# A change to a kernel

A Trainium2 kernel in raw Bass. Each change is traced through the code before it is run; then its result is given, and at the end why.

## The inputs

From the reference program:

~~~python
D_MODEL = 1024
BATCH = 1
SEQ = 512
DEPTH = 1
DEC_BATCH = 1
DEC_SEQ = 1024
PAST_LEN = 128
H_RET = 8
DK_RET = 64
DV_RET = 64
RET_CHUNK = 128
H_MLA = 4
MLA_Q_RANK = 256
MLA_KV_RANK = 128
MLA_NOPE = 128
MLA_ROPE = 64
MLA_V = 128
Q_BLOCK = 128
ROPE_BASE = 10000.0
D_MIX = H_RET * DV_RET + H_MLA * MLA_V
D_IN = 2 * H_RET * DK_RET + 2 * H_RET * DV_RET + MLA_Q_RANK + MLA_KV_RANK + MLA_ROPE
N_GROUPS = 4
EXPERTS_PER_GROUP = 8
N_EXPERTS = N_GROUPS * EXPERTS_PER_GROUP
TOP_K = 2
D_EXPERT = 512
MOE_BLOCK = 128
EPS = 1e-6
kernel_name = 'hymba_retnet_mla_hmoe_encoder'
_drawn_inputs = setup_inputs
def setup_inputs(seed: int = 0) -> dict:
    key = jax.random.key(seed)
    ks = jax.random.split(key, 20)
    f32 = jnp.float32
    nrm = lambda k, shape, scale: jax.random.normal(k, shape, f32) * scale
    base_decay = -(5.0 + jnp.arange(H_RET, dtype=f32)) * math.log(2.0)
    return {
        'x_prompt': nrm(ks[0], (BATCH, SEQ, D_MODEL), 1.0),
        'x_sample': nrm(ks[1], (DEC_BATCH, DEC_SEQ, D_MODEL), 1.0),
        'g_mix': 1.0 + nrm(ks[2], (DEPTH, D_MODEL), 0.01),
        'w_in': nrm(ks[3], (DEPTH, D_MODEL, D_IN), D_MODEL ** -0.5),
        'ret_log_decay': base_decay[None, None, :] + nrm(ks[4], (DEPTH, 2, H_RET), 0.1),
        'ret_gn_g': 1.0 + nrm(ks[5], (DEPTH, H_RET * DV_RET), 0.01),
        'mla_q_norm_g': 1.0 + nrm(ks[6], (DEPTH, MLA_Q_RANK), 0.01),
        'w_q_up': nrm(ks[7], (DEPTH, MLA_Q_RANK, H_MLA * (MLA_NOPE + MLA_ROPE)), MLA_Q_RANK ** -0.5),
        'mla_kv_norm_g': 1.0 + nrm(ks[8], (DEPTH, MLA_KV_RANK), 0.01),
        'w_kv_up': nrm(ks[9], (DEPTH, MLA_KV_RANK, H_MLA * (MLA_NOPE + MLA_V)), MLA_KV_RANK ** -0.5),
        'w_out': nrm(ks[10], (DEPTH, D_MIX, D_MODEL), D_MIX ** -0.5),
        'g_ffn': 1.0 + nrm(ks[11], (DEPTH, D_MODEL), 0.01),
        'w_router_group': nrm(ks[12], (DEPTH, D_MODEL, N_GROUPS), D_MODEL ** -0.5),
        'w_router_expert': nrm(ks[13], (DEPTH, D_MODEL, N_EXPERTS), D_MODEL ** -0.5),
        'w_exp_gate': nrm(ks[14], (DEPTH, N_EXPERTS, D_MODEL, D_EXPERT), D_MODEL ** -0.5),
        'w_exp_up': nrm(ks[15], (DEPTH, N_EXPERTS, D_MODEL, D_EXPERT), D_MODEL ** -0.5),
        'w_exp_down': nrm(ks[16], (DEPTH, N_EXPERTS, D_EXPERT, D_MODEL), D_EXPERT ** -0.5),
        'g_final': 1.0 + nrm(ks[17], (D_MODEL,), 0.01),
    }
def setup_inputs(seed=0):
    import zlib
    import numpy as np
    out = dict(_drawn_inputs(seed))
    spreads = {}
    factors = {'g_mix': 3.03,
     'ret_gn_g': 5.763,
     'mla_q_norm_g': 8.0,
     'mla_kv_norm_g': 7.256,
     'g_ffn': 3.097,
     'g_final': 5.744}
    for name, (base, spread) in spreads.items():
        noise = np.random.default_rng([zlib.crc32(name.encode()), seed]).standard_normal(out[name].shape)
        drawn = base * np.exp(spread * noise) if base else spread * noise
        out[name] = __import__('jax').numpy.asarray(drawn.astype(out[name].dtype))
    for name, factor in factors.items():
        out[name] = (out[name] * factor).astype(out[name].dtype)
    return out
~~~

## The kernel

This version passes the check below. Parts that the changes do not touch are left out, as marked.

~~~python
from contextlib import ExitStack
import numpy as np
import concourse.bass as bass
from concourse import mybir
F32 = mybir.dt.float32
F32R = mybir.dt.float32r
BF16 = mybir.dt.bfloat16
I32 = mybir.dt.int32
U32 = mybir.dt.uint32
ALU = mybir.AluOpType
ACT = mybir.ActivationFunctionType
AX = mybir.AxisListType
P = 128
D = 1024
KD = D // P
SEQS = ((0, 4), (4, 8))
TILES = 12
TOK = TILES * P
HR, DR = 8, 64
RW = HR * DR
HM, NOPE, ROPE, VD = 4, 128, 64, 128
QRANK, KVRANK = 256, 128
CW = QRANK + KVRANK + ROPE
# ... lines 24 to 26 left out
M_W = 1536
W_QN, W_KT, W_VT, W_QR, W_CAT = 0, 1024, 1536, 2048, 2560
class Steps:
    def __init__(self, eng, sem, per):
        self.eng, self.sem, self.per, self.base, self.n = eng, sem, per, 0, 0
# ... lines 32 to 44 left out
    for half in (0, 1):
        body(0, half, False)
    with eng.Fori(1, tiles // 2 - 1) as r:
        for half in (0, 1):
            body(r, half, False)
    for half in (0, 1):
        body(tiles // 2 - 1, half, half == 1)
def settle_waits(eng, tick):
    eng.sem_inc(tick, 1)
def three_passes(pe, out, st_hi, st_lo, mv_hi, mv_lo, first, last):
    pe.matmul(out, st_hi, mv_hi, start=first, stop=False)
    pe.matmul(out, st_hi, mv_lo, start=False, stop=False)
    return pe.matmul(out, st_lo, mv_hi, start=False, stop=last)
# ... lines 58 to 64 left out
def phase_sem(nc, sems, name):
    sems.append(nc.alloc_semaphore(name))
    return sems[-1]
def phase_project(nc, x_all, w_in, g_mix, g_q, g_kv, rope, ident_d, log_decay, gn_g, dist_d, index_d, span_d, mid, mixT, w_cat, absorb, shared):
    with ExitStack() as ctx:
        def sb(name, shape, dt=F32):
            return ctx.enter_context(nc.sbuf_tensor("a_" + name, shape, dt))
# ... lines 72 to 75 left out
        NST = 6
# ... lines 77 to 82 left out
        late = sb("late", [P, NST, 512])
# ... lines 84 to 95 left out
        ident = sb("ident", [P, P])
        g_col, eps = sb("g_col", [P, KD]), sb("eps", [P, 1])
        index, rate, wk = sb("index", [P, 4]), sb("rate", [P, 2, HR]), sb("wk", [P, 2, HR])
        rate2, dec = sb("rate2", [P, HR]), sb("dec", [P, HR])
        ssq, root, rstd = sb("ssq", [P, N]), sb("root", [P, N]), sb("rstd", [P, N])
# ... lines 101 to 106 left out
        gate = [late[:, i] for i in range(2)]
# ... lines 108 to 110 left out
        junk = early[:, 0:512].bitcast(BF16)
# ... lines 112 to 130 left out
        s_sq, s_root, s_rstd = sem("sq"), sem("root"), sem("rstd")
# ... lines 132 to 138 left out
        s_ps, s_sc, s_o, s_osq, s_var, s_ort, s_rs, s_nrm = (
            sem(n) for n in ("ps", "sc", "o", "osq", "var", "ort", "rs", "nrm"))
# ... lines 141 to 149 left out
        for first, tiles in SEQS:
# ... lines 151 to 572 left out
        def _(dve):
# ... lines 574 to 584 left out
            def invert(t):
                one = slice(t, t + 1)
# ... lines 587 to 597 left out
            def rotate(n, src):
# ... lines 599 to 601 left out
                one = rstd[:, t:t + 1]
# ... lines 603 to 632 left out
            def scan(t, part):
# ... lines 634 to 636 left out
                for i in due:
                    _, rows, a, b = scan_steps[i]
# ... lines 639 to 692 left out
            def latent(t):
# ... lines 694 to 697 left out
                one = rstd[:, t:t + 1]
# ... lines 699 to 714 left out
                both = c_tok[:, CW - DR:CW + DR].rearrange("p (a d) -> p a d", a=2)
# ... lines 716 to 795 left out
def out_piece(shared, table, k, c):
    first = table[k][c] * 512
    return shared[:, first:first + 512]
def phase_latent(nc, mid, w_cat, w_out, rope, ident_d, mixT, absorb, shared):
    SCALE = float(NOPE + ROPE) ** -0.5
    with ExitStack() as ctx:
        def sb(name, shape, dt=F32):
            return ctx.enter_context(nc.sbuf_tensor("c_" + name, shape, dt))
# ... lines 804 to 806 left out
        ident = sb("ident", [P, P])
        angles = sb("angles", [P, TILES, 2, DR])
        work, late = sb("work", [P, 4096]), sb("late", [P, 3, 512])
# ... lines 810 to 813 left out
        v_hi, v_lo = sb("v_hi", [P, TILES, P], F32R), sb("v_lo", [P, TILES, P], F32R)
# ... lines 815 to 817 left out
        pT3_hi, pT3_lo = sb("pT_hi", [P, 8, 512], F32R), sb("pT_lo", [P, 8, 512], F32R)
# ... lines 819 to 829 left out
        pt = ctx.enter_context(nc.psum_tensor("c_pt", [P, 1024], F32))
        po = ctx.enter_context(nc.psum_tensor("c_po", [P, 512], F32))
# ... lines 832 to 845 left out
        s_pt, s_phi, s_plo = sem("pt"), sem("phi"), sem("plo")
        s_o, s_oev, s_ost = sem("o"), sem("oev"), [sem("ost0"), sem("ost1")]
        groups = [(0, h, 0) for h in range(HM)] + [(1, h, b) for h in range(HM) for b in (1, 2)]
        NG_ = len(groups)
        units = [(s, h, b, j) for s, h, b in groups for j in range(4)]
        NU = len(units)
        halves = [SEQS[s][1] // 4 for s, _, _, _ in units]
        done = [sum(halves[:u]) for u in range(NU + 1)]
# ... lines 854 to 873 left out
        def _(sp):
# ... lines 875 to 878 left out
            def load_out(i):
# ... lines 880 to 884 left out
                first = RW + i * P if i < HM else (i - HM) * P
                sp.dma_start(o_raw[i % 2], w_out[first:first + P, :]).then_inc(s_oraw[i % 2], 16)
            def keep_out(g):
                _, h, b = groups[g]
# ... lines 889 to 923 left out
        def _(pool):
            for t in range(TILES):
                pool.wait_ge(s_chi, t + 1)
                cols = slice(t * P, (t + 1) * P)
# ... lines 928 to 935 left out
        def _(pe):
# ... lines 937 to 950 left out
            def queries(g):
                _, h, b = groups[g]
# ... lines 953 to 958 left out
                cols = slice(b * 512, (b + 1) * 512)
# ... lines 960 to 964 left out
            def rotary(n):
# ... lines 966 to 975 left out
                for j in range(2):
                    for k in range(2):
                        cols = slice((2 * n + j) * P, (2 * n + j + 1) * P)
# ... lines 979 to 999 left out
            def fold(h, c):
# ... lines 1001 to 1007 left out
                rows = slice(W_VT + h * P, W_VT + (h + 1) * P)
                cols = slice(c * 512, (c + 1) * 512)
                three_passes(pe, pz[:], w_hi[:, rows], w_lo[:, rows], w_hi[:, cols], w_lo[:, cols],
                             True, True).then_inc(s_f, 1)
            def scores(u):
                s, h, b, j = units[u]
                g = u // 4
                first, tiles = SEQS[s]
# ... lines 1016 to 1019 left out
                pe.wait_ge(s_clo, first + tiles)
# ... lines 1021 to 1030 left out
            def transposes(u, part):
                pe.wait_ge(s_pn, u + 1)
                for i, c in list(enumerate(banks(u)))[part]:
                    if bank_free(u, i):
                        pe.wait_ge(s_plo, bank_free(u, i))
                    else:
                        pe.wait_ge(s_aev, 4)
                    for k in range(4):
                        ins = pe.transpose(pt[:, c * 512 + k * P:c * 512 + (k + 1) * P],
                                           pn_sb[u % 2][:, (4 * i + k) * P:(4 * i + k + 1) * P], ident[:])
                    ins.then_inc(s_pt, 1)
            def weigh(g, part):
                s, h, b = groups[g]
                first, tiles = SEQS[s]
                pe.wait_ge(s_plo, done[4 * g + 4])
                if g:
                    pe.wait_ge(s_oev, g)
                else:
                    pe.wait_ge(s_turn, 1)
                pe.wait_ge(s_vlo, 1 if s == 0 else 3)
                for k in range(4 * part, 4 * part + 4):
# ... lines 1052 to 1057 stand in the diff
                elif u in (3, 5, 7, 9):
                    turn((u + 1) // 2)
                elif u in (4, 6):
# ... lines 1061 to 1096 left out
            for u in range(NU):
                if u + 2 < NU:
# ... lines 1099 to 1101 left out
                if u >= 4 and u % 4 == 0:
                    weigh(u // 4 - 1, 0)
                transposes(u, slice(0, 1))
                if u > 4 * HM and u % 4 == 0:
                    aside(u + 1)
# ... lines 1107 to 1114 stand in the diff
                act.wait_ge(s_ct[t % 3], 16 * (t // 3 + 1))
                cols = slice(t * P, (t + 1) * P)
                x3 = stage[t % 3].rearrange("p (k i) -> p k i", k=4)
                nc.scalar.copy(cq_hi[:, :, cols], x3[:, 0:2, :])
                nc.scalar.copy(key_hi[:, :, cols], x3[:, 2:4, :]).then_inc(s_chi, 1)
# ... lines 1120 to 1123 left out
            def take_values(b):
                act.wait_ge(s_v, 2 * b + 1)
                nc.scalar.copy(v_hi[:, 4 * b:4 * b + 4, :].rearrange("p t d -> p (t d)"),
# ... lines 1127 to 1149 left out
            def split_mix(k):
                act.wait_ge(s_oraw[k % 2], 16 * (k // 2 + 3))
                act.wait_ge(s_q, 11 if k == 0 else 12)
                if k >= 2:
                    act.wait_ge(s_f, 8)
                for c in range(2):
                    ins = nc.scalar.copy(out_piece(shared, OUT_HI, k, c), o_raw[k % 2][:, c * 512:(c + 1) * 512])
                ins.then_inc(s_ohi, 1)
# ... lines 1158 to 1162 left out
            def expo(u):
# ... lines 1164 to 1169 left out
                one = slice(u % 2, u % 2 + 1)
                nc.scalar.activation(p_sb[u % 2][:, 0:S], ps[u % 2][:, 0:S], ACT.Exp, bias=nmax[:, one],
                                     accum_out=total[:, one]).then_inc(s_exp, 1)
            def take_hi(u, part):
                g, j = u // 4, u % 4
                for i, c in list(enumerate(banks(u)))[part]:
                    act.wait_ge(s_pt, done[u] + i + 1)
                    if g:
                        act.wait_ge(s_o, weighed[g] - (1 if g > HM and i == 0 else 0))
# ... lines 1179 to 1181 left out
            def take_out(g):
                act.wait_ge(s_o, weighed[g + 1])
                if g >= 2:
                    act.wait_ge(s_ost[g % 2], 16 * (g // 2))
                nc.scalar.copy(oT[:, g % 2, :], po[:]).then_inc(s_oev, 1)
            def prepare(u):
# ... lines 1188 to 1206 left out
                elif u in (10, 11):
                    take_queries(u - 6)
                elif u in (12, 14):
# ... lines 1210 to 1217 stand in the diff
                elif u % 4 == 1 and 21 <= u <= 41:
                    take_fold((u - 17) // 8, (u - 17) // 4 % 2)
                elif u == 16:
# ... lines 1221 to 1247 left out
            for u in range(NU):
                if u + 1 < NU:
# ... lines 1250 to 1252 left out
                take_hi(u, slice(0, 1))
                if u > 4 * HM and u % 4 == 0:
                    aside(u + 1)
                if u >= 4 and u % 4 == 0:
# ... lines 1257 to 1262 stand in the diff
            def take_m(c):
                cols = slice(c * 512, (c + 1) * 512)
                dve.wait_ge(s_mhi, c + 1)
                nc.vector.scalar_tensor_tensor(out=m_lo[:, cols], in0=pt[:, cols], scalar=SCALE,
                                               in1=m_hi[:, cols].bitcast(F32), op0=ALU.mult,
                                               op1=ALU.subtract).then_inc(s_mlo, 1)
            def take_values(b):
                dve.wait_ge(s_v, 2 * b + 2)
                nc.vector.tensor_copy(v_lo[:, 4 * b:4 * b + 4, :].rearrange("p t d -> p (t d)"),
# ... lines 1272 to 1276 left out
            def rotate(n):
# ... lines 1278 to 1294 left out
                nc.vector.tensor_tensor(rot[:, n % 2, :, :, DR:2 * DR], part1, part2, ALU.add).then_inc(s_rot, 1)
# ... lines 1296 to 1303 left out
            def split_mix(k):
                dve.wait_ge(s_ohi, HM + k + 1)
                for c in range(2):
                    ins = nc.vector.tensor_tensor(out_piece(shared, OUT_LO, k, c), o_raw[k % 2][:, c * 512:(c + 1) * 512],
                                                  out_piece(shared, OUT_HI, k, c).bitcast(F32), ALU.subtract)
                ins.then_inc(s_olo, 1)
# ... lines 1310 to 1318 left out
            def normalize(u):
                S = SEQS[units[u][0]][1] * P
                one = slice(u % 2, u % 2 + 1)
                dve.wait_ge(s_exp, u + 1)
                nc.vector.reciprocal(share[:, one], total[:, one]).then_inc(s_share, 1)
                dve.wait_ge(s_share, u + 1)
                if u >= 2:
                    dve.wait_ge(s_pt, done[u - 1])
                nc.vector.tensor_scalar(pn_sb[u % 2][:, 0:S], p_sb[u % 2][:, 0:S], share[:, one], None,
                                        ALU.mult).then_inc(s_pn, 1)
            def take_lo(u):
                j = u % 4
                for i, c in enumerate(banks(u)):
                    dve.wait_ge(s_phi, done[u] + i + 1)
                    nc.vector.tensor_tensor(pT3_lo[:, 4 * i:4 * i + 4, j * P:(j + 1) * P],
                                            pt[:, c * 512:(c + 1) * 512].rearrange("p (k i) -> p k i", k=4),
                                            pT3_hi[:, 4 * i:4 * i + 4, j * P:(j + 1) * P].bitcast(F32),
                                            ALU.subtract).then_inc(s_plo, 1)
            def prepare(u):
# ... lines 1338 to 1357 left out
                elif u % 4 == 0 and 20 <= u <= 40:
                    take_queries(u // 4 + 1)
                if u % 4 == 0 and 16 <= u <= 44:
# ... lines 1361 to 1368 stand in the diff
                                    ALU.subtract).then_inc(s_wlo, 1)
            dve.wait_ge(s_whi, 2)
            nc.vector.tensor_tensor(w_lo[:, W_VT:W_QR], w_raw[:, 0:512], w_hi[:, W_VT:W_QR].bitcast(F32),
# ... lines 1372 to 1388 left out
            for u in range(NU):
                normalize(u)
                if u:
                    take_lo(u - 1)
                if u + 2 < NU:
# ... lines 1394 to 1404 stand in the diff
def raw_span(j):
    return slice(2048 * (j % 2), 2048 * (j % 2 + 1))
KB = 1024
SHARED_WORDS, SPLIT_WORDS, PLAIN_WORDS = 16384, 11264, 25536
class Map:
# ... lines 1410 to 1424 left out
    def add(self, shape, dt=F32):
# ... lines 1426 to 1431 left out
class Experts:
    def __init__(self, shared, split, plain, sem):
# ... lines 1434 to 1436 left out
        self.xT_hi, self.xT_lo = halves.add([P, D], F32R), halves.add([P, D], F32R)
        self.hT_hi, self.hT_lo = halves.add([P, FE], F32R), halves.add([P, FE], F32R)
        place = Map(plain, 84 * KB)
        self.raw = place.at([P, 3, 4096], F32, 0)
        self.y_sb = [place.at([P, D], F32, (48 + 4 * i) * KB) for i in range(2)]
        self.xg = [place.at([P, D], F32, (56 + 4 * i) * KB) for i in range(2)]
        self.act_g, self.h_sb = place.at([P, FE], F32, 80 * KB), place.at([P, FE], F32, 82 * KB)
        sb = place.add
# ... lines 1445 to 1451 stand in the diff
        self.spare = sb([P, 1], I32)
        self.blocks = sb([1, 2, NBLK], I32)
        self.n_pairs = sb([1, 2], I32)
# ... lines 1455 to 1458 left out
        self.s_gate, self.s_up, self.s_y = sem("gate"), sem("up"), sem("y")
# ... lines 1460 to 1462 left out
    def upper(self, eng, j, n, moved=False):
# ... lines 1464 to 1468 left out
        cols = raw_span(j)
        eng.copy(self.w_hi[j // 2][:, cols], self.source(j, moved)).then_inc(self.s_whi[j], 1)
    def lower(self, eng, j, n, moved=False):
        eng.wait_ge(self.s_whi[j], n + 1)
        cols = raw_span(j)
        eng.tensor_tensor(self.w_lo[j // 2][:, cols], self.source(j, moved),
                          self.w_hi[j // 2][:, cols].bitcast(F32), ALU.subtract).then_inc(self.s_wlo[j], 1)
def phase_mix(nc, block, sems, shared, split, plain, acc, ex, mixT, x_all, g_ffn, w_rg, w_re, ident_d, route_d, blocks_d, x_mid,
              h_rows, table, s_tick, s_tock, w_exp):
    with ExitStack() as ctx:
# ... lines 1479 to 1481 left out
        sb = place.add
# ... lines 1483 to 1490 left out
        ident, g_row = ex.ident, ex.g_row
        route = sb([P, 2 * NE + 2 * P])
        e_id, e_grp = route[:, 0:NE], route[:, NE:2 * NE]
        before, ones = route[:, 2 * NE:2 * NE + P], route[:, 2 * NE + P:]
        ex.ones = ones
        w_r, g_col = sb([P, KD, NG + NE]), sb([P, KD])
        eps = sb([P, 1])
        junk = sb([P, D], BF16)
        ssq, root, rstd = sb([P, 1]), sb([P, 1]), sb([P, 1])
# ... lines 1500 to 1510 left out
        odds, part = sb([P, NG + 1]), sb([P, NG + 1])
# ... lines 1512 to 1515 left out
        po = [acc[:, 1024 * i:1024 * (i + 1)] for i in range(2)]
# ... lines 1517 to 1520 left out
        s_mhi, s_mlo, s_po, s_x2, s_sq, s_root, s_rstd, s_h = (
            sem(n) for n in ("mhi", "mlo", "po", "x2", "sq", "root", "rstd", "h"))
        s_ht, s_htev, s_r, s_rev, s_hot, s_pp, s_spot = (sem(n) for n in ("ht", "htev", "r", "rev", "hot", "pp", "spot"))
# ... lines 1524 to 1528 left out
        def _(sp):
# ... lines 1530 to 1556 left out
        def _(pool):
            nc.gpsimd.memset(eps[:], EPS).then_inc(s_init, 1)
            spare = empty[:].rearrange("p (m n a) -> p m n a", n=P, a=2)
# ... lines 1560 to 1593 left out
        def _(pe):
            def project(t, half):
                pe.wait_ge(s_mlo, t + 1)
                pe.wait_ge(s_x2, t - 1 if not isinstance(t, int) else max(0, t - 1))
                for b in range(2):
                    for k in range(KD):
                        rows = slice(k * P, (k + 1) * P)
# ... lines 1601 to 1636 left out
        def _(act):
# ... lines 1638 to 1669 left out
        def _(dve):
# ... lines 1671 to 1709 left out
            def tile(r, half, last):
# ... lines 1711 to 1715 left out
                nc.vector.tensor_tensor(x2[:, half, :], po[half], xr[:, half, :], ALU.add).then_inc(s_x2, 1)
# ... lines 1717 to 1719 left out
                nc.vector.scalar_tensor_tensor(out=h_sb[:, half, :], in0=x2[:, half, :], scalar=rstd[:, 0:1],
                                               in1=g_row[:], op0=ALU.mult, op1=ALU.mult).then_inc(s_h, 1)
# ... lines 1722 to 1727 left out
                settle_waits(dve, s_tock)
                steps.chain(nc.vector.max(g8max[:], g8[:]))
                settle_waits(dve, s_tock)
# ... lines 1731 to 1738 left out
                settle_waits(dve, s_tock)
                steps.chain(nc.vector.max(e8[:], lem[:]))
                settle_waits(dve, s_tock)
# ... lines 1742 to 1746 left out
                nc.vector.tensor_tensor(hot[:, 2, :], hot[:, 0, :], hot[:, 1, :], ALU.add).then_inc(s_hot, 1)
# ... lines 1748 to 1756 left out
        def count_blocks(dve):
# ... lines 1758 to 1768 left out
            nc.vector.tensor_reduce(gone[:], uses[:], AX.X, ALU.add)
            tail.chain(nc.vector.tensor_scalar(who[:], who[:], float(NE - 1), None, ALU.min))
            tail.chain(nc.vector.tensor_tensor(base[:], step_no[:], gone[:], ALU.subtract))
            tail.chain(nc.vector.tensor_scalar(base[:], base[:], 1.0, float(P), ALU.add, ALU.mult))
            nc.vector.tensor_copy(blocks[:, 0, NE:], who[0:1, :])
            nc.vector.tensor_scalar(blocks[:, 1, NE:], base[0:1, :], float(ROWS - P), None, ALU.min)
            tail.chain(nc.vector.tensor_scalar(many_i[:, 0:1], incl[:, NE - 1:NE], float(NE + 1), None, ALU.add))
            tail.chain(nc.vector.tensor_scalar(many_i[:, 0:1], many_i[:, 0:1], 1, None, ALU.logical_shift_right))
            nc.vector.tensor_copy(n_pairs[:, 0:1], many_i[0:1, 0:1])
            nc.vector.tensor_scalar(n_pairs[:, 1:2], many_i[0:1, 0:1], float(-NE // 2), None, ALU.add).then_inc(ex.s_pairs, 1)
        return s_h, count_blocks
def phase_experts(nc, block, sems, split, plain, acc, ex, w_exp, h_rows, table, s_tick, x_mid, g_final, out, s_normed, count_blocks):
    KF = FE // P
    with ExitStack() as ctx:
# ... lines 1783 to 1795 stand in the diff
        s_raw, s_whi, s_wlo = ex.s_raw, ex.s_whi, ex.s_wlo
        s_xt, s_xhi, s_xlo = sem("xt"), sem("xhi"), sem("xlo")
        s_lists, s_copied, s_coded = sem("lists"), sem("copied"), sem("coded")
        s_late, s_xg, s_store = ([sem(f"{n}{i}") for i in range(2)] for n in ("late", "xg", "store"))
        s_gate, s_up, s_y = ex.s_gate, ex.s_up, ex.s_y
        s_silu, s_h, s_ht, s_hhi, s_hlo = (sem(n) for n in ("silu", "h", "ht", "hhi", "hlo"))
# ... lines 1802 to 1804 left out
        s_sq, s_root, s_rstd, s_out, s_kept = (sem(n) for n in ("sq", "root", "rstd", "out", "kept"))
        s_diag, s_across, s_both, s_twice, s_index = (sem(n) for n in ("diag", "across", "both", "twice", "index"))
        s_za, s_zb, s_late_out = sem("za"), sem("zb"), sem("late_out")
        py_end, p_twice, p_across = acc[:, 1024:2048], px, acc[:, 3584:3584 + P]
# ... lines 1809 to 1814 stand in the diff
        def each_block(eng, body):
            for half in range(2):
                body(0, half, False)
            eng.wait_ge(ex.s_pairs, 1)
# ... lines 1819 to 1826 left out
        def _(sp):
# ... lines 1828 to 1846 left out
            for j in (4, 5):
                sp.wait_ge(s_wlo[j - 4], 2 * last + 2)
                sp.dma_start(ex.source(j, True), w_exp[2][e_end][:, span(j)]).then_inc(ex.s_moved[j - 4], 16)
# ... lines 1850 to 1857 left out
            for j in (2, 3):
                sp.wait_ge(s_wlo[j], 2 * last + 2)
                fetch(j)
# ... lines 1861 to 1872 stand in the diff
        @block.gpsimd
        def _(pool):
            x_rows = x_mid.rearrange("t p n -> (t p) n")
            by_place = table.rearrange("(r x) a -> r (x a)", x=NE)
            def gather_rows(half, index):
                pool.indirect_dma_start(out=xg[half][:], out_offset=None, in_=h_rows,
                                        in_offset=bass.IndirectOffsetOnAxis(ap=index, axis=0),
                                        bounds_check=ROWS - 1, oob_is_err=False).then_inc(s_xg[half], 16)
            def add_rows(n, half, index):
                pool.wait_ge(s_ya, n + 1)
                pool.wait_ge(s_yd, n + 1)
                settle_waits(pool, s_tick)
                pool.indirect_dma_start(out=x_rows, out_offset=bass.IndirectOffsetOnAxis(ap=index, axis=0),
                                        in_=y_sb[half][:], in_offset=None, bounds_check=ROWS - 1,
                                        oob_is_err=False, compute_op=ALU.add).then_inc(s_store[half], 16)
            def list_late(half, n):
                row = pool.value_load(blocks[0:1, 1, bass.ds(n, 1)], min_val=0, max_val=ROWS - P)
                e = pool.value_load(blocks[0:1, 0, bass.ds(n, 1)], min_val=0, max_val=NE - 1)
                pool.dma_start(late[half][:], by_place[bass.ds(row, P), bass.ds(2 * e, 2)]).then_inc(s_late[half], 16)
            pool.dma_start(lists.rearrange("p e a -> p (e a)"), by_place[0:P, :]).then_inc(s_lists, 16)
            pool.wait_ge(s_lists, 16)
            settle_waits(pool, s_tick)
            for half in range(2):
                gather_rows(half, lists[:, half, 0:1])
            for n in range(NE - 4):
                half = n % 2
                if n >= 2:
                    pool.wait_ge(s_ya, n - 1)
# ... lines 1901 to 1907 stand in the diff
                if n >= 2:
                    pool.wait_ge(s_store[half], 16 * (n // 2))
                if n:
                    add_rows(n - 1, 1 - half, lists[:, n - 1, 0:1])
            nc.gpsimd.tensor_copy(code[1], lists[:, NE - 5, 0:1]).then_inc(s_coded, 1)
            pool.wait_ge(s_coded, 3)
            pool.wait_ge(ex.s_pairs, 1)
            def take_list(r, half):
                n = 2 * r + half
                pool.wait_ge(s_store[half], 16 * r)
# ... lines 1918 to 1941 stand in the diff
                pool.indirect_dma_start(out=xg[half][:], out_offset=None, in_=x_rows,
                                        in_offset=bass.IndirectOffsetOnAxis(ap=code[half], axis=0),
                                        bounds_check=ROWS - 1, oob_is_err=False).then_inc(s_xg[half], 16)
            pool.wait_ge(s_xg[0], 16 * (last + 2))
            pool.wait_ge(s_ya, 2 * last + 1)
            pool.wait_ge(s_yd, 2 * last + 1)
            nc.gpsimd.tensor_tensor(xg[0][:], xg[0][:], y_sb[0][:], ALU.add).then_inc(s_za, 1)
            out_rows = out.rearrange("t p n -> (t p) n")
            pool.wait_ge(s_kept, 16 * TILES)
            pool.wait_ge(s_index, 3)
            for half in range(2):
                pool.wait_ge(s_out, TILES + half + 1)
                settle_waits(pool, s_tick)
                pool.indirect_dma_start(out=out_rows, out_offset=bass.IndirectOffsetOnAxis(
                    ap=code[1] if half else ex.spare[:], axis=0), in_=xg[half][:], in_offset=None,
                    bounds_check=ROWS - 1, oob_is_err=False).then_inc(s_late_out, 16)
        @block.tensor
        def _(pe):
# ... lines 1960 to 1964 left out
            def take_in(m, acc, n):
                for k in range(KD):
                    if k % 4 == 0:
                        pe.wait_ge(s_wlo[2 * m + k // 4], n + 1)
                    rows, cols = slice(k * P, (k + 1) * P), slice(k * FE, (k + 1) * FE)
# ... lines 1970 to 1972 left out
            def give_out(n, ks, py=py, own=False):
# ... lines 1974 to 1978 left out
                for k in ks:
                    if k % 2 == 0:
                        pe.wait_ge(s_wlo[4 + k // 2], n + 1)
                    for b in range(2):
                        rows, cols = slice(k * P, (k + 1) * P), slice(k * D + b * 512, k * D + (b + 1) * 512)
# ... lines 1984 to 1986 left out
            def turn_hidden(n):
                pe.wait_ge(s_h, n + 1)
# ... lines 1989 to 1991 left out
                ins.then_inc(s_ht, 1)
            pe.wait_ge(s_xg[0], 16)
            transpose_rows(0, 0)
            transpose_rows(1, 0)
            def step(r, half, final):
                n = 2 * r + half
                pe.wait_ge(s_xlo, 2 * (n + 1))
                pe.wait_ge(s_h, n)
                take_in(0, pg, n).then_inc(s_gate, 1)
                take_in(1, pu, n).then_inc(s_up, 1)
                if not (final and half):
                    pe.wait_ge(s_xg[1 - half], 16 * (r + half + 1))
# ... lines 2004 to 2012 left out
            pe.wait_ge(s_diag, 1)
            pe.matmul(p_across, ex.ones, diag, start=True, stop=True).then_inc(s_across, 1)
            give_out(2 * last + 1, range(KF), py_end, True).then_inc(s_y, 1)
            pe.wait_ge(s_both, 1)
            pe.wait_ge(s_ya, 2 * last + 1)
            pe.wait_ge(s_yd, 2 * last + 1)
            for b in range(2):
                cols = slice(b * 512, (b + 1) * 512)
# ... lines 2021 to 2023 left out
        def _(act):
# ... lines 2025 to 2030 left out
            def take_y(n, r, half):
                act.wait_ge(s_y, n + 1)
                act.wait_ge(s_copied, n + 1)
                act.wait_ge(s_store[half], 16 * r)
                nc.scalar.activation(y_sb[half][:, 0:512], py[:, 0:512], ACT.Copy,
                                     scale=gate[half][:, 0:1]).then_inc(s_ya, 1)
            def late(n, first, moved=False):
                split(4, n, moved)
                split(5, n, moved)
                act.wait_ge(s_ht, n + 1)
                if not first:
                    act.wait_ge(s_y, n)
                nc.scalar.copy(hT_hi[:], ph[:]).then_inc(s_hhi, 1)
            def step(r, half, final):
                n = 2 * r + half
                again = not (isinstance(r, int) and n == 0)
# ... lines 2047 to 2052 stand in the diff
                    split(3, n)
                if isinstance(r, int):
# ... lines 2055 to 2077 stand in the diff
            square(TILES, xg[0][:])
            act.wait_ge(s_zb, 2)
            square(TILES + 1, xg[1][:])
        @block.vector
        def _(dve):
            def split(j, n, moved=False):
                ex.lower(nc.vector, j, n, moved)
            def rows_lo(n):
                for b in range(2):
                    cols = slice(b * 512, (b + 1) * 512)
                    dve.wait_ge(s_xhi, 2 * n + b + 1)
                    nc.vector.tensor_tensor(xT_lo[:, cols], px[:, cols], xT_hi[:, cols].bitcast(F32),
                                            ALU.subtract).then_inc(s_xlo, 1)
            def take_y(n, r, half):
                dve.wait_ge(s_y, n + 1)
                dve.wait_ge(s_copied, n + 1)
                dve.wait_ge(s_store[half], 16 * r)
                nc.vector.tensor_scalar(y_sb[half][:, 512:1024], py[:, 512:1024], gate[half][:, 0:1], None,
                                        ALU.mult).then_inc(s_yd, 1)
            nc.vector.memset(eps[:], EPS).then_inc(s_eps, 1)
            def hidden(n):
                dve.wait_ge(s_silu, n + 1)
                dve.wait_ge(s_up, n + 1)
                nc.vector.tensor_tensor(h_sb[:], act_g[:], pu[:], ALU.mult).then_inc(s_h, 1)
            def late(n, moved=False):
                dve.wait_ge(s_hhi, n + 1)
                nc.vector.tensor_tensor(hT_lo[:], ph[:], hT_hi[:].bitcast(F32), ALU.subtract).then_inc(s_hlo, 1)
                split(4, n, moved)
                split(5, n, moved)
            def step(r, half, final):
                n = 2 * r + half
                again = not (isinstance(r, int) and n == 0)
                if again:
# ... lines 2111 to 2116 stand in the diff
                    split(3, n)
                else:
                    count_blocks(dve)
                if isinstance(r, int):
# ... lines 2121 to 2145 stand in the diff
                dve.wait_ge(s_root, i + 1)
                nc.vector.reciprocal(rstd[:, one], root[:, one]).then_inc(s_rstd, 1)
                dve.wait_ge(s_rstd, i + 1)
# ... lines 2149 to 2154 stand in the diff
                    nc.vector.tensor_tensor(xg[1][:], xg[1][:], p_twice, ALU.add).then_inc(s_zb, 1)
                    dve.wait_ge(s_zb, 1)
                    dve.wait_ge(s_y, 2 * last + 2)
                    nc.vector.scalar_tensor_tensor(out=xg[1][:], in0=py_end, scalar=gate[1][:, 0:1], in1=xg[1][:],
                                                   op0=ALU.mult, op1=ALU.add).then_inc(s_zb, 1)
                scale(i, x_sum[t])
            for half in range(2):
                scale(TILES + half, xg[half][:])
def tables():
    inv = np.float32(1) / (10000.0 ** (np.arange(0, DR, 2) / DR)).astype(np.float32)
    pos = np.concatenate([np.arange(n * P, dtype=np.float32) for _, n in SEQS])
# ... lines 2166 to 2192 left out
def build(nc, d, out):
    def scratch(name, shape, dt=F32):
        return nc.dram_tensor("s_" + name, shape, dt, kind="Internal").ap()
    mid = scratch("mid", (TILES, P, M_W))
# ... lines 2197 to 2200 left out
    with ExitStack() as ctx:
        s_tick, s_tock = (ctx.enter_context(nc.semaphore(n)) for n in ("tick", "tock"))
        shared = ctx.enter_context(nc.sbuf_tensor("shared", [P, SHARED_WORDS], F32R))
# ... lines 2204 to 2209 left out
        split = ctx.enter_context(nc.sbuf_tensor("split", [P, SPLIT_WORDS], F32R))
        plain = ctx.enter_context(nc.sbuf_tensor("plain", [P, PLAIN_WORDS], F32))
        ex = Experts(shared, split, plain, lambda name: phase_sem(nc, sems, "e_" + name))
        acc = ctx.enter_context(nc.psum_tensor("acc", [P, 4096], F32))
        block = ctx.enter_context(nc.Block())
        s_normed, count_blocks = phase_mix(
            nc, block, sems, shared, split, plain, acc, ex, mixT, d["x"], d["g_ffn"], d["w_rg"], d["w_re"], d["ident"],
            d["route"], d["blocks"], x_mid, h_rows.rearrange("(t p) n -> t p n", p=P), table, s_tick, s_tock, w_exp)
        phase_experts(nc, block, sems, split, plain, acc, ex, w_exp, h_rows, table, s_tick, x_mid, d["g_final"], out,
# ... lines 2219 to 2234 left out
    cut = SEQS[0][1] * P
    return y[:, :cut], y[:, cut:]
~~~

## The check

Each version is built for the chip and then run in the instruction-level simulator with its race detector on. The run must end, and the outputs must be finite and agree with the reference within bounds. A version can fail by a data race, a semaphore race, a deadlock, NaN or inf, wrong values, a read of memory that it has not written, or a refusal by the build. The simulator fills memory that was never written with NaN and refuses most reads of bytes that still belong to an earlier tile.

## Change 1, to the kernel above

~~~diff
--- before.py
+++ after.py
@@ -1052,6 +1052,15 @@
                     ins = three_passes(pe, po[:], v_hi[:, first + k, :], v_lo[:, first + k, :],
                                        pT3_hi[:, k, :], pT3_lo[:, k, :], k == 0, k == tiles - 1)
                 ins.then_inc(s_o, 1)
+            def weigh_last(pair):
+                first, tiles = SEQS[groups[NG_ - 1][0]]
+                pe.wait_ge(s_plo, done[NU - 2 + 2 * pair])
+                pe.wait_ge(s_oev, NG_ - 1)
+                cols = slice(256 * pair, 256 * (pair + 1))
+                for k in range(tiles):
+                    ins = three_passes(pe, po[:, cols], v_hi[:, first + k, :], v_lo[:, first + k, :],
+                                       pT3_hi[:, k, cols], pT3_lo[:, k, cols], k == 0, k == tiles - 1)
+                ins.then_inc(s_o, 1)
             def prepare(u):
                 if u in (0, 1):
                     rotary(u + 2)
@@ -1107,8 +1116,9 @@
                     weigh(u // 4 - 1, 1)
                 transposes(u, slice(1, 2))
                 prepare(u)
-            for part in range(2):
-                weigh(NG_ - 1, part)
+                if u == NU - 2:
+                    weigh_last(0)
+            weigh_last(1)
         @block.scalar
         def _(act):
             def split_tile(t):
@@ -1210,8 +1220,8 @@
                     take_values(u // 2 - 5)
                 if u in (14, 22, 30, 38):
                     split_out(u // 8 - 1)
-                elif u in (39, 42, 45, 46):
-                    split_mix((39, 42, 45, 46).index(u))
+                elif u in (39, 42):
+                    split_mix((39, 42).index(u))
             def aside(u):
                 if u % 4 == 0 and 20 <= u <= 40:
                     take_queries(u // 4 + 1)
@@ -1257,6 +1267,8 @@
                     take_out(u // 4 - 1)
                 take_hi(u, slice(1, 2))
                 prepare(u)
+            split_mix(2)
+            split_mix(3)
             take_out(NG_ - 1)
         @block.vector
         def _(dve):
@@ -1361,8 +1373,8 @@
                     take_fold((u - 16) // 8, (u - 16) // 4 % 2)
                 if u in (14, 22, 30, 38):
                     split_out(u // 8 - 1)
-                elif u in (39, 42, 45, 46):
-                    split_mix((39, 42, 45, 46).index(u))
+                elif u in (39, 42):
+                    split_mix((39, 42).index(u))
             nc.vector.memset(key_lo[DR:P, 1, :].bitcast(F32), 0.0).then_inc(s_zero, 1)
             dve.wait_ge(s_whi, 1)
             nc.vector.tensor_tensor(w_lo[:, 0:W_VT], absorb[:], w_hi[:, 0:W_VT].bitcast(F32),
@@ -1394,11 +1406,14 @@
                     peak(u + 2)
                 prepare(u)
             take_lo(NU - 1)
+            split_mix(2)
+            split_mix(3)
 NE, NG, EPG = 32, 4, 8
 FE = 512
 ROWS = TILES * P
 MORE = 2 * ROWS // (P + 1)
 AHEAD = 5
+EARLY = 3
 NBLK = NE + MORE + AHEAD
 NEVER = 1.0e30
 NOWHERE = 1 << 20
@@ -1445,7 +1460,7 @@
         self.ident = sb([P, P])
         self.g_row, self.eps = sb([P, D]), sb([P, 1])
         self.lists = sb([P, NE, 2], I32)
-        self.late = [sb([P, 2], I32) for _ in range(2)]
+        self.late, self.mid = ([sb([P, 2], I32) for _ in range(2)] for _ in range(2))
         self.code = [sb([P, 1], I32) for _ in range(2)]
         self.gate = [sb([P, 1]) for _ in range(2)]
         self.ssq, self.root, self.rstd = (sb([P, TILES + 3]) for _ in range(3))
@@ -1783,13 +1798,12 @@
         def sem(name):
             return phase_sem(nc, sems, "e_" + name)
         ident, w_hi, w_lo, raw = ex.ident, ex.w_hi, ex.w_lo, ex.raw
-        lists, late, code, xg, y_sb, gate = ex.lists, ex.late, ex.code, ex.xg, ex.y_sb, ex.gate
+        lists, late, mid, code, xg, y_sb, gate = ex.lists, ex.late, ex.mid, ex.code, ex.xg, ex.y_sb, ex.gate
         xT_hi, xT_lo, act_g, h_sb = ex.xT_hi, ex.xT_lo, ex.act_g, ex.h_sb
         hT_hi, hT_lo, g_row, eps = ex.hT_hi, ex.hT_lo, ex.g_row, ex.eps
         ssq, root, rstd = ex.ssq, ex.root, ex.rstd
         blocks, n_pairs = ex.blocks, ex.n_pairs
         x_sum = [raw[:, t // 4, (t % 4) * D:(t % 4 + 1) * D] for t in range(TILES)]
-        junk = act_g[:].bitcast(BF16)
         py, px = acc[:, 0:1024], acc[:, 2048:3072]
         pg, pu, ph = acc[:, 1024:1536], acc[:, 1536:2048], acc[:, 3072:3584]
         s_const = sem("const")
@@ -1809,6 +1823,7 @@
         diag, both = h_sb[:, 0:P], h_sb[:, P:2 * P]
         id_a, id_b, hits = (h_sb[:, 2 * P + i:2 * P + i + 1] for i in range(3))
         order = list(range(4, TILES)) + list(range(4))
+        spare_row = y_sb[1][:, 0:512].bitcast(BF16)
         span = raw_span
         def last_pair(eng):
             return eng.value_load(n_pairs[0:1, 1:2], min_val=0, max_val=(MORE + 1) // 2) + (NE // 2 - 1)
@@ -1861,12 +1876,12 @@
             for j in (4, 5):
                 sp.wait_ge(s_wlo[j], 2 * last + 1)
                 fetch(j)
-            for i in range(3):
+            for i in range(EARLY):
                 keep(i)
             for j in (0, 1):
                 sp.wait_ge(s_wlo[4 + j], 2 * last + 2)
                 fetch(j)
-            for i in range(3, TILES):
+            for i in range(EARLY, TILES):
                 keep(i)
             sp.wait_ge(s_kept, 16 * TILES)
             sp.wait_ge(s_late_out, 32)
@@ -1901,7 +1916,9 @@
                     pool.wait_ge(s_yd, n - 1)
                 nc.gpsimd.tensor_copy(gate[half], lists[:, n, 1:2].bitcast(F32)).then_inc(s_copied, 1)
                 if n + 2 >= NE - 4:
-                    nc.gpsimd.tensor_copy(late[half], lists[:, n + 2, :]).then_inc(s_coded, 1)
+                    nc.gpsimd.tensor_copy(mid[half], lists[:, n + 2, :]).then_inc(s_coded, 1)
+                if n == NE - 8:
+                    pool.dma_start(late[0], by_place[0:P, 2 * NE - 4:2 * NE - 2]).then_inc(s_late[0], 16)
                 pool.wait_ge(s_xt, 2 * n + 2)
                 settle_waits(pool, s_tick)
                 gather_rows(half, lists[:, n + 2, 0:1])
@@ -1918,24 +1935,29 @@
                 pool.wait_ge(s_ya, n - 1)
                 pool.wait_ge(s_yd, n - 1)
                 settle_waits(pool, s_tick)
-                nc.gpsimd.tensor_copy(code[half], late[half][:, 0:1])
-                nc.gpsimd.tensor_copy(gate[half], late[half][:, 1:2].bitcast(F32)).then_inc(s_copied, 1)
+                nc.gpsimd.tensor_copy(code[half], mid[half][:, 0:1])
+                nc.gpsimd.tensor_copy(gate[half], mid[half][:, 1:2].bitcast(F32)).then_inc(s_copied, 1)
                 pool.wait_ge(s_copied, n + 1)
             last = last_pair(pool)
             with pool.Fori(NE // 2 - 2, last) as r:
                 for half in range(2):
                     n = 2 * r + half
-                    take_list(r, half)
-                    pool.wait_ge(s_xg[half], 16 * (r + 1))
-                    list_late(half, n + 2)
+                    pool.wait_ge(s_xg[1 - half], 16 * (r + half + 1))
+                    pool.wait_ge(s_coded, n - NE + 7)
+                    list_late(1 - half, n + 3)
                     pool.wait_ge(s_late[half], 16 * (r - NE // 2 + 3))
                     pool.wait_ge(s_xt, 2 * n + 2)
                     settle_waits(pool, s_tick)
                     gather_rows(half, late[half][:, 0:1])
+                    take_list(r, half)
+                    settle_waits(pool, s_tick)
+                    nc.gpsimd.tensor_copy(mid[half], late[half][:]).then_inc(s_coded, 1)
                     add_rows(n - 1, 1 - half, code[1 - half])
+            pool.wait_ge(s_coded, 2 * last - NE + 7)
             take_list(last, 0)
             add_rows(2 * last - 1, 1, code[1])
             take_list(last, 1)
+            pool.wait_ge(s_late[0], 16 * (last - NE // 2 + 3))
             pool.wait_ge(s_xt, 4 * last + 4)
             settle_waits(pool, s_tick)
             for half in range(2):
@@ -2047,6 +2069,8 @@
                 if again:
                     split(0, n)
                 rows_hi(n)
+                if final and half:
+                    take_y(n - 2, r - 1, half)
                 if again:
                     split(1, n)
                     split(2, n)
@@ -2055,23 +2079,24 @@
                     if n:
                         late(0, True)
                 else:
-                    take_y(n - 2, r - 1, half)
+                    if not (final and half):
+                        take_y(n - 2, r - 1, half)
                     late(n - 1, False)
                 act.wait_ge(s_gate, n + 1)
                 nc.scalar.activation(act_g[:], pg[:], ACT.Silu).then_inc(s_silu, 1)
             last = each_block(act, step)
             act.wait_ge(s_eps, 1)
             nc.scalar.activation(root[:, TILES + 2:], eps[:], ACT.Sqrt, bias=eps[:])
-            take_y(2 * last, last, 0)
-            late(2 * last + 1, False, True)
             def square(i, rows):
                 one = slice(i, i + 1)
-                nc.scalar.activation(junk, rows, ACT.Square, accum_out=ssq[:, one]).then_inc(s_sq, 1)
+                nc.scalar.activation(spare_row, rows, ACT.Square, accum_out=ssq[:, one]).then_inc(s_sq, 1)
                 act.wait_ge(s_sq, i + 1)
                 nc.scalar.activation(root[:, one], ssq[:, one], ACT.Sqrt, bias=eps[:],
                                      scale=1.0 / D).then_inc(s_root, 1)
-            act.wait_ge(s_h, 2 * last + 2)
             for i, t in enumerate(order):
+                if i == EARLY:
+                    take_y(2 * last, last, 0)
+                    late(2 * last + 1, False, True)
                 act.wait_ge(s_xmid[t // 2], 16)
                 square(i, x_sum[t])
             act.wait_ge(s_za, 1)
@@ -2111,6 +2136,8 @@
                     split(0, n)
                     hidden(n - 1)
                 rows_lo(n)
+                if final and half:
+                    take_y(n - 2, r - 1, half)
                 if again:
                     split(1, n)
                     split(2, n)
@@ -2121,25 +2148,11 @@
                     if n:
                         late(0)
                 else:
-                    take_y(n - 2, r - 1, half)
+                    if not (final and half):
+                        take_y(n - 2, r - 1, half)
                     late(n - 1)
             last = each_block(dve, step)
             hidden(2 * last + 1)
-            take_y(2 * last, last, 0)
-            dve.wait_ge(s_copied, 2 * last + 2)
-            dve.wait_ge(s_ht, 2 * last + 2)
-            nc.vector.tensor_copy(id_a, code[0])
-            nc.vector.tensor_copy(id_b, code[1]).then_inc(s_index, 1)
-            dve.wait_ge(s_index, 1)
-            nc.vector.tensor_scalar(diag, ident[:], id_b, None, ALU.mult).then_inc(s_diag, 1)
-            late(2 * last + 1, True)
-            dve.wait_ge(s_across, 1)
-            nc.vector.tensor_scalar(both, p_across, id_a, None, ALU.is_equal).then_inc(s_both, 1)
-            dve.wait_ge(s_both, 1)
-            nc.vector.tensor_reduce(hits, both, AX.X, ALU.add).then_inc(s_index, 1)
-            dve.wait_ge(s_index, 2)
-            nc.vector.scalar_tensor_tensor(out=ex.spare[:], in0=hits, scalar=float(NOWHERE), in1=id_a, op0=ALU.mult,
-                                           op1=ALU.add).then_inc(s_index, 1)
             dve.wait_ge(s_const, 16)
             def scale(i, rows):
                 one = slice(i, i + 1)
@@ -2149,6 +2162,22 @@
                 nc.vector.scalar_tensor_tensor(out=rows, in0=rows, scalar=rstd[:, one], in1=g_row[:],
                                                op0=ALU.mult, op1=ALU.mult).then_inc(s_out, 1)
             for i, t in enumerate(order):
+                if i == EARLY:
+                    take_y(2 * last, last, 0)
+                    dve.wait_ge(s_copied, 2 * last + 2)
+                    dve.wait_ge(s_ht, 2 * last + 2)
+                    nc.vector.tensor_copy(id_a, code[0])
+                    nc.vector.tensor_copy(id_b, code[1]).then_inc(s_index, 1)
+                    dve.wait_ge(s_index, 1)
+                    nc.vector.tensor_scalar(diag, ident[:], id_b, None, ALU.mult).then_inc(s_diag, 1)
+                    late(2 * last + 1, True)
+                    dve.wait_ge(s_across, 1)
+                    nc.vector.tensor_scalar(both, p_across, id_a, None, ALU.is_equal).then_inc(s_both, 1)
+                    dve.wait_ge(s_both, 1)
+                    nc.vector.tensor_reduce(hits, both, AX.X, ALU.add).then_inc(s_index, 1)
+                    dve.wait_ge(s_index, 2)
+                    nc.vector.scalar_tensor_tensor(out=ex.spare[:], in0=hits, scalar=float(NOWHERE), in1=id_a, op0=ALU.mult,
+                                                   op1=ALU.add).then_inc(s_index, 1)
                 if i == TILES - 2:
                     dve.wait_ge(s_twice, 1)
                     dve.wait_ge(s_xg[1], 16 * (last + 2))
~~~

### Trace

1. The hunks, in order.
 - PE `weigh_last(pair)`: `po` columns 256*pair on, `pT3_*` columns, waits on `s_plo` and `s_oev`, increments `s_o`. It replaces `weigh(NG_ - 1, part)`.
 - ACT and DVE `split_mix(2)`, `split_mix(3)` move from u = 45, 46 to after the loop.
 - `EARLY = 3`. New `mid` tiles, two [P,2] I32. `junk` over `act_g` becomes `spare_row` over `y_sb[1][:, 0:512]`.
 - SP: `keep` ranges use `EARLY`.
 - Pool: `mid` takes the list copies, `late[0]` is prefetched at n = 24, the late loop is reordered with `list_late(1 - half, n + 3)`, `s_coded` counts onward.
 - ACT and DVE: `take_y(n - 2)` of the final odd step moves up. `take_y(2 * last)`, `late(2 * last + 1)` and the index work move to i == 3. ACT's `wait_ge(s_h, 2 * last + 2)` is removed.

2. `weigh_last` inputs. NG_ = 12, NU = 48. Pair 0 waits `s_plo >= done[46]`, which covers units 44 and 45, that is j = 0, 1 and columns 0:256. Pair 1 waits `done[48]`, columns 256:512. Units 46 and 47 write columns 256:512 of `pT3_hi` and `pT3_lo`, disjoint from pair 0's reads. `s_oev >= 11` comes from `take_out(10)` at ACT's u = 44. `v_lo` was already waited for by earlier weighs of sequence 1 in the same queue.

3. Does `start=True` of pair 1 spoil pair 0 in the same bank? The Trainium skill's PSUM page says `first_mm` clears the bits of the whole bank, not data. Pair 0's eight k trips are all issued before pair 1 and matmuls complete in program order, so no group is half open. Pair 1 overwrites only its own columns.

4. Does pair 0 block PE at u = 46? It needs `take_lo(45)`, issued by DVE at u = 46 after `normalize(46)`. That needs scores issued at u = 44 and `take_hi(45)` from `transposes(45)`. Nothing there needs PE's u = 47. `s_o` gains two increments for the last group, as the two parts gave before; `take_out(11)` waits `weighed[12]`, and the waits of `take_hi(46)`, `take_hi(47)` are at most `weighed[11]`, already met.

5. Moved `split_mix`. k = 2 waits `s_oraw[0] >= 64`, loads i = 0, 2, 4, 6; load 6 needs only the earlier user of that buffer. DVE waits `s_ohi >= 7`, then 8, from ACT, and ACT does not wait on DVE's k = 2 for k = 3. SP's loader body is left out, but no load past i = 7 follows, and the writes only become later. ACT's `take_out(11)` coming after them cannot be something they wait on: their inputs are `s_oraw`, `s_q`, `s_f`.

6. Pool static part. n = 26, 27 copy lists 28, 29 into `mid[0]`, `mid[1]`; `s_coded` is 2, then 3 with `code[1]` (list 27). At n = 24 columns `2 * NE - 4` = 60:62 (expert 30) go to `late[0]`. No other writer or reader touches `late[0]` then. `s_late[0]` becomes 16.

7. First loop trip, r = 14, half 0, n = 28. `s_xg[1] >= 240`: gathers 1, 3, …, 29 are 15. `s_coded >= 3`. `list_late(1, 31)` fills `late[1]`. `s_late[0] >= 16` is the prefetch. The gather for 30 uses `late[0]` after `s_xt >= 58`. `take_list`: `s_store[0] >= 224`, adds 0, 2, …, 26 being 14. `code[0]`, `gate[0]` take list 28, then `mid[0]` takes list 30, `s_coded` 4. `add_rows(27, 1, code[1])` uses list 27.

8. Next trip, half 1, n = 29. `s_xg[0] >= 16 * 16`: gathers 0…30 are 16, so the index read of `late[0]` is over. `s_coded >= 4` means the copy to `mid[0]` is over. `list_late(0, 32)` may overwrite. `s_late[1] >= 16` is list 31. `take_list` reads `mid[1]`, list 29; its store wait of 224 counts odd adds 1…25, 13, plus 27. `mid[1]` becomes list 31. Can `mid` be overwritten while read? `wait_ge(s_copied, n + 1)` precedes it, and both copies use the same partitions on Pool, whose queue is FIFO per core. Closed.

9. Middle and last trips. After trip m `s_coded` is m - 24; trip n waits n - 25, so exactly the previous trip. At r = last - 1, half 1, n = 2*last - 1: `list_late(0, 2*last + 2)`. With MORE = 23, last is at most 27, index 56, inside NBLK = 60. After the loop `s_coded >= 2*last - 25` holds; `mid[0]`, `mid[1]` hold lists 2*last and 2*last + 1. `s_late[0]` had 1 + (last - 14) DMAs, matching the wait 16*(last - 13). The smallest last, 15, gives one trip, the same counts.

10. Pool against the y path: could the gather before `take_list` make a ring? `take_list(n)` needs `s_ya >= n - 1`, made in ACT step n; `add_rows(n - 1)` needs step n + 1, whose rows were gathered in trip n - 1. No cycle.

11. Final step, n = 2*last + 1: `take_y(n - 2)` now before `split(1, n)`. It needs `s_y >= n - 1`. Only `give_out(2*last + 1)` stands after PE's loop, and `late(n - 1)` waits `s_y >= n - 1` before producing hT, so `give_out(n - 2)` belongs to PE step n - 1 and does not need split 1 to 3 of step n. The PE lines themselves are partly left out. The guards `final and half` and its negation issue it once, both when r is a register and when half is 0.

12. Deferred block. Squares and scales 0 to 2 need `s_xmid`, hence adds through 2*last - 1. Those need `s_ya >= 2*last`, supplied in the final step. SP fetches x tiles 4 on, where `s_wlo[4] >= 2*last + 1` comes from `late(2*last)`. It then does `keep(0..2)`, needing outputs 0 to 2, before fetching 0, 1, which waits for the deferred splits. DVE and ACT reach those at i == 3, after three scales. PE waits for `s_diag` first, issued by DVE before its `late`; no ring. The final pool gathers do not need `take_y(2*last)`; `s_za` waits `s_ya` and `s_yd` at 2*last + 1.

13. `spare_row`. [P,512] fp32 as bf16 is [P,1024], matching a row. Can the first square overwrite `y_sb[1]` while add 2*last - 1 still reads it? ACT waits `s_xmid`. The SP wait is left out, but a fetch of `x_mid` can be right only after that add has landed; the late rows are corrected only for 2*last and 2*last + 1. So `s_xmid` carries `s_store[1]`. The tail uses `y_sb[0]` and `py_end`; PE's operand lines for `p_twice` are left out, though its waits name block 2*last, half 0. The dropped `s_h` wait guarded `act_g`, no longer written there.

14. Index work. `id_a`, `diag`, `both` live in `h_sb`; DVE waits `s_ht >= 2*last + 2` first. `s_index` reaches 3 before Pool's store. Early scales touch only `raw`, `root`, `rstd`, `g_row`. `mid` holds 16 bytes a partition; the Map's total cannot be formed.

15. Weighing: the riskiest new access is ACT's square into `y_sb[1]`, closed by `act.wait_ge(s_xmid[t // 2], 16)` through SP. The reuse of `late[1 - half]` is closed by the `s_xg` and `s_coded` waits. No fault was found, so a pass is expected, with residual doubt over the SP lines left out.

Verdict before the run: it passes the check (chance of passing: 83 in 100).

### Result

The version passed the check. It also gave the right result on a Trainium2 chip.

## Why change 1 passed

A near version failed with a data race:

~~~text
RaceCondition: Single-core race (core 0)
READ(s_x_mid) without proper synchronization with prior op WRITE(s_x_mid) that updates e_store0 to 240, but this READ only waited on e_store0 >= 224 since its last clear or decrement (12 increments before that are not counted). Both are SDMA packets (numbered per (queue, engine) ring, over the whole run, in the order their producers registered them): prior is packet #149 on SWDGE queue 0 (qPoolDynamic) engine 1; current is packet #150 on SWDGE queue 0 (qPoolDynamic) engine 0: different SDMA engines of one queue, and nothing but a waited semaphore orders packets across engines. Remedy: wait the [cut]
[cut]
~~~

From that version to this one:

~~~diff
--- before.py
+++ after.py
@@ -1954,7 +1954,7 @@
                     nc.gpsimd.tensor_copy(mid[half], late[half][:]).then_inc(s_coded, 1)
                     add_rows(n - 1, 1 - half, code[1 - half])
-            add_rows(2 * last - 1, 1, code[1])
             pool.wait_ge(s_coded, 2 * last - NE + 7)
             take_list(last, 0)
+            add_rows(2 * last - 1, 1, code[1])
             take_list(last, 1)
             pool.wait_ge(s_late[0], 16 * (last - NE // 2 + 3))
~~~

The riskiest place is the chain of accumulating DMAs into `x_mid`. Each `add_rows` reads rows of `x_mid` and writes them back later, so the add before it must have landed. The Trainium skill's DMA page states this rule: wait for the earlier DMA's semaphore, because queue order is not enough.

In the loop, `take_list(r, half)` supplies the wait, `pool.wait_ge(s_store[half], 16 * r)`, before `add_rows(n - 1, 1 - half, code[1 - half])`. It covers every earlier add of the other parity. After the loop, `take_list(last, 0)` waits for `s_store[0]` at 16 * last before `add_rows(2 * last - 1, 1, code[1])`.

The near version put that add first. The message fits last = 15. The loop's final add is block 28, the fifteenth on `s_store[0]`, which raises it to 240. The last wait on it was 224, from `take_list(14, 0)`. Block 29's add then read `s_x_mid` unordered. The message does not name the reading instruction, but the printed code leaves only this add: the later gathers from `x_rows` stand behind the wait for 240.

In the passing version the wait for 240 precedes block 29's add. The reused `late`, `mid` and `code` tiles are held by the `s_xg`, `s_coded`, `s_copied` and `s_store` waits; `take_list` waits for `s_store[half]` before it overwrites `code[half]`, which the earlier add read as its index.

The trace in hindsight. The forecast was right. Steps 7 to 9 decided it, and their counts recompute: 14 adds give 224, last is at most 27, index 56 is below 60. They used the store waits only as counts and never noted that `take_list(last, 0)` orders the add of 2*last - 1 behind the add of 2*last - 2, the place where the near version broke.

Step 12 is incomplete at "SP fetches x tiles 4 on, where `s_wlo[4] >= 2*last + 1`". That wait is real and stands before `keep(0..2)`, but it is the wait of fetch 4, which by the layout of `x_sum` holds tiles 8 and 9. The three early tiles are 4, 5 and 6, in fetches 2 and 3, which wait `s_wlo[j]` at 2*last + 2; the step does not name those waits.

Steps 5, 11, 12 and 13 rested partly on left-out lines. The pass settles, for the simulator's run, step 13's doubt about `spare_row`. Values of last other than the run's are not run.

To carry over. When accumulating DMAs into one DRAM tensor alternate between two completion semaphores and nearby calls are reordered, check that before each add, the epilogue's included, the issuer has waited for the previous add's full count on the other semaphore.
